# A change to a kernel

A Trainium2 kernel in raw Bass. Each change is traced through the code before it is run; then its result is given, and at the end why.

## The inputs

From the reference program:

~~~python
D_MODEL = 1024
BATCH = 1
SEQ = 512
DEPTH = 2
HEAD_DIM = 64
A_HEADS = 6
A_PATTERNS = ((128, 1), (512, 4), (2048, 16))
B_HEADS = 6
C_Q_HEADS = 6
C_KV_HEADS = 2
C_GROUP = C_Q_HEADS // C_KV_HEADS
C_WINDOW = 128
N_BRANCHES = 3
A_WIDTH = A_HEADS * HEAD_DIM
B_WIDTH = B_HEADS * HEAD_DIM
C_Q_WIDTH = C_Q_HEADS * HEAD_DIM
C_KV_WIDTH = C_KV_HEADS * HEAD_DIM
IN_SIZES = (A_WIDTH, A_WIDTH, A_WIDTH, B_WIDTH, B_WIDTH, B_WIDTH, B_HEADS,
            C_Q_WIDTH, C_KV_WIDTH, C_KV_WIDTH, N_BRANCHES * D_MODEL)
IN_COLS = sum(IN_SIZES)
BLOCK = 128
ROPE_THETA = 10000.0
RMS_EPS = 1e-6
NEG_INF = -1e30
PEER_HEADS = 8
PEER_DK = 256
PEER_DK_HALF = PEER_DK // 2
N_KEYS = 128
N_EXPERTS = N_KEYS * N_KEYS
PEER_TOPK = 16
PEER_CHUNK = 128
kernel_name = "hybrid_dilated_fox_swasink_peer"
_drawn_inputs = setup_inputs
def setup_inputs(seed: int = 0) -> dict:
    key = jax.random.key(seed)
    ks = jax.random.split(key, 18)
    f32 = jnp.float32
    def nrm(k, shape, scale):
        return jax.random.normal(k, shape, f32) * scale
    return {
        "x": nrm(ks[0], (BATCH, SEQ, D_MODEL), 1.0),
        "positions": jnp.broadcast_to(jnp.arange(SEQ, dtype=jnp.int32), (BATCH, SEQ)),
        "norm1_g": 1.0 + nrm(ks[1], (DEPTH, D_MODEL), 0.05),
        "w_in": nrm(ks[2], (DEPTH, D_MODEL, IN_COLS), D_MODEL ** -0.5),
        "b_forget": 2.0 + nrm(ks[3], (DEPTH, B_HEADS), 0.5),
        "sinks": nrm(ks[4], (DEPTH, C_Q_HEADS), 0.5),
        "b_gate": nrm(ks[5], (DEPTH, N_BRANCHES, D_MODEL), 0.1),
        "w_br_a": nrm(ks[6], (DEPTH, A_WIDTH, D_MODEL), A_WIDTH ** -0.5),
        "w_br_b": nrm(ks[7], (DEPTH, B_WIDTH, D_MODEL), B_WIDTH ** -0.5),
        "w_br_c": nrm(ks[8], (DEPTH, C_Q_WIDTH, D_MODEL), C_Q_WIDTH ** -0.5),
        "w_out": nrm(ks[9], (DEPTH, D_MODEL, D_MODEL), D_MODEL ** -0.5),
        "norm2_g": 1.0 + nrm(ks[10], (DEPTH, D_MODEL), 0.05),
        "peer_wq": nrm(ks[11], (DEPTH, D_MODEL, PEER_HEADS * PEER_DK), D_MODEL ** -0.5),
        "peer_k1": nrm(ks[12], (DEPTH, N_KEYS, PEER_DK_HALF), PEER_DK_HALF ** -0.5),
        "peer_k2": nrm(ks[13], (DEPTH, N_KEYS, PEER_DK_HALF), PEER_DK_HALF ** -0.5),
        "peer_u": nrm(ks[14], (DEPTH, N_EXPERTS, D_MODEL), D_MODEL ** -0.5),
        "peer_v": nrm(ks[15], (DEPTH, N_EXPERTS, D_MODEL), PEER_HEADS ** -0.5),
        "final_g": 1.0 + nrm(ks[16], (D_MODEL,), 0.05),
    }
def setup_inputs(seed=0):
    import zlib
    import numpy as np
    out = dict(_drawn_inputs(seed))
    spreads = {}
    factors = {'sinks': 5.131}
    for name, (base, spread) in spreads.items():
        noise = np.random.default_rng([zlib.crc32(name.encode()), seed]).standard_normal(out[name].shape)
        drawn = base * np.exp(spread * noise) if base else spread * noise
        out[name] = __import__('jax').numpy.asarray(drawn.astype(out[name].dtype))
    for name, factor in factors.items():
        out[name] = (out[name] * factor).astype(out[name].dtype)
    return out
~~~

## The kernel

This version passes the check below. Parts that the changes do not touch are left out, as marked.

~~~python
from contextlib import ExitStack
import numpy as np
import concourse.bass as bass
from concourse import mybir
ALU = mybir.AluOpType
ACT = mybir.ActivationFunctionType
F32 = mybir.dt.float32
F32R = mybir.dt.float32r
I32 = mybir.dt.int32
U32 = mybir.dt.uint32
AX = mybir.AxisListType
P = 128
T, D = 512, 1024
NT, NK = T // P, D // P
DH = 64
HEADS = 6
HP = HEADS // 2
TOPK = 16
PH = 8
RMS_EPS = 1e-6
SCALE = DH ** -0.5
MASKED = -1e30 / SCALE
CW = 2048
KV_CHUNKS, KV_COLS = 2, 4 * DH
PROJ_CHUNKS, PROJ_PARTS, PROJ_COLS = 4, 2, 454
F_COL, QA_COL, VA_COL = 0, 2 * HEADS, 2 * HEADS + 5 * P
OUT_PARTS = 2
EARLY, EARLY_CHUNKS = 4, 2
C_ATT, C_MRG, C_OUT, C_WQ, C_U, C_V = KV_CHUNKS + HP * PROJ_CHUNKS, NK * 3, 4, PH, 64, 64
P_MRG = C_ATT // 2
P_OUT = P_MRG + C_MRG // 2
P_WQ = P_OUT + C_OUT // 2
P_U = P_WQ + C_WQ // 2
P_V = P_U + C_U // 2
PAIRS = P_V + C_V // 2
BRANCHES = 3
TRANSPOSED = [(QA_COL, 0, "q"), (QA_COL + P, 0, "k"), (QA_COL + 2 * P, 2, "q"), (None, 2, "k"),
              (QA_COL + 3 * P, 1, "q"), (QA_COL + 4 * P, 1, "k")]
HB, F_BANK = (0, 1, 2, 4, 5, 6), 3
F_ROWS = 32 * (HP - 1) + 4
STEPS = [(br, qi) for br in (0, 2, 1) for qi in range(NT)]
NW = len(STEPS)
NU = 2 * NW
NG = NW // NT
PROJ_BANK = 4
TURN_BANK, O_BANK, GATE_BANK = 2, 3, 4
OUT_BANK = (2, 3, 0, 1), (4, 5, 6, 7)
PRE_SLOTS = 2
SLOTS = PRE_SLOTS + 2 * NW
FILLED = SLOTS - 1
PROJ_GROUPS = PROJ_CHUNKS * NT * NK // 2
EARLY_GROUPS, EARLY_FIRST, EARLY_LAST = EARLY * NK, 3, 5
SPLIT_HI_AT, SPLIT_LO_AT = {0: 0, 3: 1, 6: 2, 9: 3}, {1: 0, 4: 1, 7: 2, 10: 3}
LAST_HI_AT, LAST_LO_AT = {0: 0, 7: 1}, {1: 0, 8: 1}
EVICT_AT = {4: [(0, 0), (0, 1)], 5: [(0, 2)], 6: [(0, 3)], 10: [(1, 0)], 11: [(1, 1)], 12: [(1, 2), (1, 3)]}
ROPE_AT = (8, 9, 11)
FIND_STEPS = 18
EXP_STEP, IDX_STEP = 8, 13
NEAR, FAR = 4, 4
CANDS = NEAR * TOPK + (TOPK - NEAR) * FAR
NDT = NT - 1
TD = NDT * P
ROWED = NT - 1
E = 32
TU = TD - E
KQ = P // E
E_TILE, E_ROWS = NDT - 1, slice(P - E, P)
G_RING, G_PER_STEP, G_TOK = 4, 3, 4
GROUPS = TD // G_TOK
G_STEPS = GROUPS // G_PER_STEP
J_G = FIND_STEPS // 2
J_TAIL = J_G + G_STEPS // 2
SLICE = 32
SLICES = TD // SLICE
PER_SLICE = SLICE // G_TOK
V_LOADS, I_PER_LOAD = 16, 8
V_CHUNKS = C_V // V_LOADS
NR = 7
ROW_OPS = E + 2 * P
G_ROWS, TAIL_STEPS = 3, C_U - FIND_STEPS - G_STEPS
ROWS_IN_G = G_ROWS * (G_STEPS - 1)
FIRST_ROWS = 96
U_ROW_OPS = E + FIRST_ROWS
TAIL_ROWS = U_ROW_OPS - ROWS_IN_G
V_ROW_OPS = ROW_OPS - U_ROW_OPS
V_ROW_CHUNKS = C_V - 2
E_GELU, E_WEIGH, E_TURN, E_COPY = 12, 14, 20, 24
OH_ACT = (1, 2)
HALF = CW // 2
HALVED = range(2, FIND_STEPS)
GATE_PARTS = 4
FIRST_PAIR, REST_PAIR = 0, 8
TWO_PI = 2 * np.pi
ROUND = 1.5 * 2.0 ** 23
PI_PARTS = (6.28125, 0.00193500518798828125, TWO_PI - 6.28125 - 0.00193500518798828125)
PI_BELOW = float(np.nextafter(np.float32(np.pi), np.float32(0)))
def wait_alone(eng, sem, value, passed):
    eng.wait_ge(sem, value)
    eng.sem_inc(passed, 1)
class Count:
    def __init__(self, sem):
        self.sem, self.n = sem, 0
    def __call__(self, ins):
        ins.then_inc(self.sem, 1)
        self.n += 1
        return self.n
class Chain:
    def __init__(self, eng, sem, before, per, passed=None):
        self.eng, self.sem, self.before, self.per, self.n = eng, sem, before, per, 0
        self.passed = passed
# ... lines 111 to 117 left out
    def end(self):
        assert self.n == self.per, (self.n, self.per)
def bc(ap, axis, n):
    ap = ap.unsqueeze(axis)
    shape = list(ap.shape)
    shape[axis] = n
    return ap.broadcast_to(shape)
def early_groups(i):
    if i <= PRE_SLOTS:
        return EARLY_FIRST * i
    spread = EARLY_GROUPS - EARLY_FIRST * PRE_SLOTS - EARLY_LAST
    return EARLY_GROUPS if i > SLOTS else EARLY_FIRST * PRE_SLOTS + spread * (i - PRE_SLOTS) // (SLOTS - PRE_SLOTS)
def merge_chunk(M):
    return EARLY_CHUNKS + M // 2 if M < EARLY else M
def blocks(br, qi):
    return list(range(max(0, qi - 1) if br == 2 else 0, qi + 1))
def build(nc, a, out):
    DEPTH = a["bgate"].shape[1]
    act_d = nc.dram_tensor("act_d", (C_U, P, 2 * TD), F32, kind="Internal").ap()
    gate_d = nc.dram_tensor("gate_d", (SLICES, P, P * SLICE), F32, kind="Internal").ap()
    with ExitStack() as ctx:
        def sb(name, shape, dt=F32, to=ctx):
            return to.enter_context(nc.sbuf_tensor(name, shape, dt))
        def sem(name):
            return ctx.enter_context(nc.semaphore(name))
        ps = [ctx.enter_context(nc.psum_tensor(f"bank{i}", [P, T], F32)) for i in range(8)]
        h = sb("h", [P, NT, D])
        xT_hi, xT_lo = sb("xT_hi", [P, NK, T], F32R), sb("xT_lo", [P, NK, T], F32R)
        raw = [sb(f"raw{s}", [P, CW]) for s in range(2)]
        hi = [sb(f"hi{s}", [P, CW], F32R) for s in range(2)]
        lo = [sb(f"lo{s}", [P, CW], F32R) for s in range(2)]
        ident, iota = sb("ident_sb", [P, P]), sb("iota_sb", [P, P])
        mask = {0: sb("mask_a", [P, T]), 1: sb("mask_b", [P, T]), 2: sb("mask_c", [P, 2 * P])}
        select = sb("select_sb", [P, 2, P], F32R)
        norm_g = sb("norm_g", [P, 2 * DEPTH, NK])
        final_g = raw[1][:, 0:D]
# ... lines 154 to 157 left out
        cos, sin = sb("cos", [P, NT, 32]), sb("sin", [P, NT, 32])
        pos_i, pos_f = sb("pos_i", [P, NT], I32), sb("pos_f", [P, NT])
        eps, one = sb("eps", [P, 1]), sb("one", [P, 1])
        zero_r = sb("zero_r", [P, T], F32R)
        ss, rms, rstd = sb("ss", [P, NT]), sb("rms", [P, NT]), sb("rstd", [P, NT])
# ... lines 163 to 169 left out
        v_ab = sb("v_ab", [P, NT, 2 * P], to=heads)
# ... lines 171 to 175 left out
        lg = sb("lg", [P, 2, 2, T], to=heads)
# ... lines 177 to 183 left out
        xs = sb("xs", [P, NT, D], to=merge)
# ... lines 185 to 187 left out
        select_in = sb("select_in", [P, 2, P], to=start)
# ... lines 189 to 221 left out
        w_lo, w_hi = sb("w_lo", [P, 2, 2, TD], F32R, weigh), sb("w_hi", [P, 2, 2, TD], F32R, weigh)
        act_in = sb("act_in", [P, 2, 2, TD], to=weigh)
        weigh.close()
        first_in, x_in, consts_in = sem("first_in"), sem("x_in"), sem("consts_in")
        dve_passed, pool_passed, sp_passed, act_passed = (
            sem(n) for n in ("dve_passed", "pool_passed", "sp_passed", "act_passed"))
        raw_in = [sem(f"raw_in{s}") for s in range(2)]
        hi_done, lo_done, w_used = sem("hi_done"), sem("lo_done"), sem("w_used")
        hi0_done, lo0_done = sem("hi0_done"), sem("lo0_done")
        tables_link, tables_ready, angle_ready = sem("tables_link"), sem("tables_ready"), sem("angle_ready")
        zeros_ready = sem("zeros_ready")
        h_done, square_link, rstd_link, xs_done, x_ps, x_hi, x_lo = (
            sem(n) for n in ("h_done", "square_link", "rstd_link", "xs_done", "x_ps", "x_hi", "x_lo"))
        kv_flat = kv[:].rearrange("p t m c d -> p t (m c d)")
# ... lines 236 to 262 left out
        final_in, out_ready, stored = sem("final_in"), sem("out_ready"), sem("stored")
        CR = 2
        first_loads = [(pos_i, a["pos"]), (sin, a["inv_freq"]), (select_in, a["select"])]
        x_loads = [(h, a["x"]), (ident, a["ident"]), (norm_g, a["norm_g"])]
        loads = [(iota, a["iota"]), (mask[0], a["mask_a"]), (mask[1], a["mask_b"]), (mask[2], a["mask_c"]),
                 (bgate, a["bgate"]), (bforget, a["bforget"]), (sink, a["sink"]),
                 (keysT, a["keysT"])]
        CONSTS = 16 * len(loads)
        block = ctx.enter_context(nc.Block())
        @block.sync
        def _(sp):
            for dst, src in first_loads:
                sp.dma_start(dst[:], src).then_inc(first_in, 16)
            for dst, src in x_loads:
                sp.dma_start(dst[:], src).then_inc(x_in, 16)
            def load_raw(p, s):
                sp.wait_ge(lo_done, 2 * p + s + 1)
                sp.dma_start(raw[s][:], a["stream"][2 * p + s]).then_inc(raw_in[s], 16)
            for l in range(DEPTH):
                lp, done = l * PAIRS, l * C_V
                def load_act(j, s):
                    wait_alone(sp, act_out[s], 16 * (l * (C_U // 2) + j) + 16, sp_passed)
                    sp.wait_ge(w_done, done + 2 * j + s + 1)
                    sp.dma_start(act_in[:, s].rearrange("p i t -> p (i t)"), act_d[2 * j + s]).then_inc(act_ld[s], 16)
                def load_gates(v, slot):
                    cols = bass.ds(v * I_PER_LOAD * SLICE, I_PER_LOAD * SLICE)
                    sp.wait_ge(prod_done, done + V_CHUNKS * v - V_CHUNKS)
                    sp.dma_start(gate_in[:, slot].rearrange("p q i t -> p q (i t)"),
                                 gate_d[:, :, cols].rearrange("q j f -> j q f")).then_inc(gate_ld[slot], 16)
                def first_gates(v, part):
                    cols = slice(v * I_PER_LOAD * SLICE, (v + 1) * I_PER_LOAD * SLICE)
                    q = slice(part * SLICES // GATE_PARTS, (part + 1) * SLICES // GATE_PARTS)
                    sp.dma_start(gate_in[:, v, q].rearrange("p q i t -> p q (i t)"),
                                 gate_d[q, :, cols].rearrange("q j f -> j q f")).then_inc(gate_ld[v], 16)
                def v_loads(v, slot, last=False):
                    for c in range(V_CHUNKS):
                        load_raw(lp + P_V + v * V_CHUNKS // 2 + c // 2, c % 2)
                        load_act(v * V_CHUNKS // 2 + c // 2, c % 2)
                        if c == 1 and not last:
                            load_gates(v + 1, 1 - slot)
                def load_weights(first, end):
                    with sp.Fori(first, end) as j:
                        for s in range(2):
                            load_raw(lp + j, s)
                load_weights(0, P_V - 5)
                for s in range(2):
                    wait_alone(sp, gate_out[s], 16 * (SLICES // 2) * (l + 1), sp_passed)
                wait_alone(sp, g_ev, GROUPS * (l + 1) + G_RING, sp_passed)
                for j in range(2 * GATE_PARTS):
                    first_gates(j // GATE_PARTS, j % GATE_PARTS)
                    load_raw(lp + P_V - 5 + j // 2, j % 2)
                wait_alone(sp, g_ps, GROUPS * (l + 1) + G_RING, sp_passed)
                for s in range(2):
                    load_act(0, s)
# ... lines 317 to 327 left out
                v_loads(V_LOADS - 1, 1, last=True)
            sp.wait_ge(lo_done, 2 * DEPTH * PAIRS + CR)
            sp.dma_start(final_g, a["final_g"]).then_inc(final_in, 16)
            for tt in range(NT):
                sp.wait_ge(out_ready, tt + 1)
                sp.dma_start(out[tt], xs[:, tt]).then_inc(stored, 16)
            sp.wait_ge(stored, 16 * NT)
        @block.gpsimd
        def _(pool):
            pool.memset(zero_r[:].bitcast(F32), 0.0).then_inc(zeros_ready, 1)
            for dst, src in loads:
                pool.dma_start(dst[:], src).then_inc(consts_in, 16)
            for l in range(DEPTH):
                lp = l * PAIRS
                with pool.Fori(0, HP) as hp:
                    b = l * HP + hp
                    wait_alone(pool, proj_ev, 2 * NT * b + 2 * NT, pool_passed)
                    wait_alone(pool, pv_done, NW * b + 1, pool_passed)
                    pool.tensor_copy(v_ab[:], proj[:, :, VA_COL:VA_COL + 2 * P]).then_inc(v_copied, 1)
                def split_lo(p, s):
                    pool.wait_ge(hi_done, 2 * p + s + 1)
                    pool.tensor_tensor(lo[s][:], raw[s][:], hi[s][:].bitcast(F32), ALU.subtract).then_inc(lo_done, 1)
                wait_alone(pool, out_ps, OUT_PARTS * (NT - 1) * l + 1, pool_passed)
                pool.dma_start(x_row[:], a["norm_rows"][l]).then_inc(norm_in, 16)
                wait_alone(pool, lo_done, 2 * (lp + P_WQ) + 1 + CR, pool_passed)
                split_lo(lp + P_WQ, 1)
                with pool.Fori(1, C_WQ // 2 + 1) as j:
                    for s in range(2):
                        split_lo(lp + P_WQ + j, s)
                for c in HALVED:
                    s = c % 2
                    for i in range(2):
                        half = slice(i * HALF, (i + 1) * HALF)
                        if i == 0:
                            pool.wait_ge(hi0_done, len(HALVED) * l + c - 1)
                        else:
                            pool.wait_ge(hi_done, 2 * (lp + P_U) + c + 1)
                        pool.tensor_tensor(lo[s][:, half], raw[s][:, half], hi[s][:, half].bitcast(F32),
                                           ALU.subtract).then_inc(lo_done if i else lo0_done, 1)
                split_lo(lp + P_U + J_G, 0)
                wait_alone(pool, ids_done, 2 * l + 2, pool_passed)
                for n in range(ROW_OPS):
                    N, k = ROW_OPS * l + n, (n - E) % P
                    if N >= NR:
                        wait_alone(pool, row_done, N - NR + 1, pool_passed)
                    which = ids_e[:, n:n + 1] if n < E else ids[:, k:k + 1]
                    pool.indirect_dma_start(rows[:, N % NR], None, a["u_rows" if n < E + P else "v_rows"],
                                            bass.IndirectOffsetOnAxis(which, 0)
                                            ).then_inc(rows_in[N % NR], 16)
        @block.scalar
        def _(act):
            def split_hi(p, s):
                act.wait_ge(raw_in[s], 16 * p + 16)
                act.wait_ge(w_used, 2 * p + s + 1)
                act.activation(hi[s][:], raw[s][:], ACT.Copy).then_inc(hi_done, 1)
            def ahead(p, s):
                split_hi(p + s, 1 - s)
            def tile(tt):
                return slice(tt * P, tt * P + P)
            act.sem_inc(q_ev, CR)
            act.sem_inc(sc_ev, CR)
            act.sem_inc(gelu0, 1)
            act.sem_inc(idx_ev, 1)
            act.sem_inc(gelu1, 1)
            act.sem_inc(g_ev, G_RING)
            act.wait_ge(first_in, 16 * len(first_loads))
            act.activation(select[:], select_in[:], ACT.Copy)
            act.wait_ge(angle_ready, 1)
            act.activation(sin[:], sin[:], ACT.Sin)
            act.activation(cos[:], cos[:], ACT.Sin).then_inc(tables_ready, 1)
            def squares(q):
                act.activation(rms[:, 0:1], eps[:], ACT.Sqrt)
                link = Chain(act, square_link, 2 * NT * q, 2 * NT)
                for tt in range(NT):
                    act.wait_ge(h_done, NT * q + tt + 1)
                    link(act.activation(xs[:, tt], h[:, tt], ACT.Square, accum_out=ss[:, tt:tt + 1]))
                    link(act.activation(rms[:, tt:tt + 1], ss[:, tt:tt + 1], ACT.Sqrt, scale=1.0 / D, bias=eps[:, 0:1]))
                link.end()
            def x_split_hi(q):
                for k in range(NK):
                    act.wait_ge(x_ps, NK * q + k + 1)
                    act.activation(xT_hi[:, k], ps[k][:], ACT.Copy, scale=norm_g[:, q, k:k + 1]).then_inc(x_hi, 1)
            for l in range(DEPTH):
                lp = l * PAIRS
                squares(2 * l)
                split_hi(lp, 0)
                x_split_hi(2 * l)
                act.wait_ge(consts_in, CONSTS)
                for s in range(KV_CHUNKS):
                    ahead(lp, s)
                act.wait_ge(w_used, 2 * lp + KV_CHUNKS + CR)
                for tt in range(NT):
                    for copy in range(2):
# ... lines 421 to 423 left out
                def proj_evict(b, r, tt):
# ... lines 425 to 428 left out
                    else:
                        act.wait_ge(w_used, 2 * (lp + KV_CHUNKS // 2 + (b - l * HP) * (PROJ_CHUNKS // 2) + r) + 2 + CR)
                    act.activation(proj[:, tt, r * PROJ_COLS:(r + 1) * PROJ_COLS],
                                   ps[PROJ_BANK + tt][:, 0:PROJ_COLS], ACT.Copy).then_inc(proj_ev, 1)
# ... lines 433 to 480 left out
                def tasks(hp, w, last):
                    at = LAST_HI_AT if last else SPLIT_HI_AT
                    if w in at:
                        c = at[w]
                        ahead(lp + KV_CHUNKS // 2 + (hp + 1) * (PROJ_CHUNKS // 2) + c // 2, c % 2)
                def o_hi_split(b, hp, g):
                    act.wait_ge(pv_done, NW * b + NT * g + NT + 1)
                    act.activation(oT_hi[:, bass.ds(hp * 3 + STEPS[NT * g][0], 1), :].rearrange("p o t -> p (o t)"),
                                   ps[O_BANK][:], ACT.Copy).then_inc(o_hi, 1)
# ... lines 490 to 510 left out
                def q_evac(n, s):
                    act.wait_ge(w_used, 2 * (lp + P_WQ) + n + 1 + CR)
                    act.wait_ge(sc_ps, l * PH + n + 1)
                    for half in range(2):
                        last = act.activation(qhT[:, s, half], ps[2 * s + half][:], ACT.Copy)
                    last.then_inc(q_ev, 1)
                def s_evac(n, s):
                    act.wait_ge(sc_ps, l * PH + n + 1 + CR)
                    for half in range(2):
                        last = act.activation(scores[:, n, half], ps[4 + 2 * s + half][:].rearrange("p (a n) -> p a n", a=NT), ACT.Copy)
                    last.then_inc(sc_ev, 1)
# ... lines 522 to 543 left out
                def store_act(j, s):
                    wait_alone(act, gelu0, l * C_U + 2 * j + s + 2, act_passed)
                    act.wait_ge(gelu1, l * C_U + 2 * j + s + 2)
                    act.dma_start(act_d[2 * j + s], act_s[:, s].rearrange("p i t -> p (i t)")).then_inc(act_out[s], 16)
# ... lines 548 to 581 left out
                def store_gates(w):
                    act.wait_ge(g_ev, l * GROUPS + (w + 1) * PER_SLICE + G_RING)
                    act.dma_start(gate_d[w], gate_s[:, w % 2].rearrange("p i t -> p (i t)")).then_inc(gate_out[w % 2], 16)
# ... lines 585 to 611 left out
                def weights_hi(k, s):
                    act.wait_ge(prod_done, l * C_V + k + 1)
                    act.wait_ge(w_used, 2 * (lp + P_V) + k + 1)
                    act.activation(w_hi[:, s], act_in[:, s], ACT.Copy).then_inc(w_hi_done, 1)
# ... lines 616 to 622 left out
                def gelu_rows(first, end):
                    act.wait_ge(row_done, ROW_OPS * l + E + end)
                    act.activation(w_row[:, first:end], act_row[:, first:end], ACT.Gelu).then_inc(row_gelu, 1)
                def v_steps(j, last_pair=False):
                    for s in range(2):
                        if not (last_pair and s == 1):
                            ahead(lp + P_V + j, s)
                            weights_hi(2 * j + s + 1, 1 - s)
# ... lines 631 to 634 left out
                with act.Fori(REST_PAIR, C_V // 2 - 1) as j:
                    v_steps(j)
                v_steps(C_V // 2 - 1, True)
            squares(2 * DEPTH)
        @block.vector
        def _(dve):
            def split_lo(p, s):
                dve.wait_ge(hi_done, 2 * p + s + 1)
                dve.tensor_tensor(lo[s][:], raw[s][:], hi[s][:].bitcast(F32), ALU.subtract).then_inc(lo_done, 1)
            def ahead(p, s):
                split_lo(p + s, 1 - s)
            dve.sem_inc(lo_done, CR)
            dve.sem_inc(o_lo, 1)
            dve.sem_inc(gated, CR)
            dve.sem_inc(w_done, CR)
            link = Chain(dve, tables_link, 0, 12)
            dve.memset(eps[:], RMS_EPS)
            dve.wait_ge(zeros_ready, 1)
            link(dve.memset(one[:], 1.0))
            dve.wait_ge(first_in, 16 * len(first_loads))
            link(dve.tensor_copy(pos_f[:], pos_i[:]))
            link(dve.tensor_tensor(sin[:], bc(pos_f[:], 2, 32), sin[:], ALU.mult))
            turns = lg[:, 0, 0, 0:P].rearrange("p (a b) -> p a b", a=NT)
            link(dve.tensor_scalar(turns, sin[:], 1.0 / TWO_PI, ROUND, ALU.mult, ALU.add))
            link(dve.tensor_scalar(turns, turns, ROUND, None, ALU.subtract))
            for c in PI_PARTS:
                link(dve.scalar_tensor_tensor(out=sin[:], in0=turns, scalar=-c, in1=sin[:], op0=ALU.mult, op1=ALU.add))
            link(dve.tensor_scalar(sin[:], sin[:], -PI_BELOW, PI_BELOW, ALU.max, ALU.min))
            link(dve.tensor_scalar(turns, sin[:], TWO_PI / 4, -TWO_PI, ALU.is_gt, ALU.mult))
            link(dve.scalar_tensor_tensor(out=cos[:], in0=sin[:], scalar=TWO_PI / 4, in1=turns, op0=ALU.add, op1=ALU.add))
            link(dve.tensor_scalar(cos[:], cos[:], -PI_BELOW, PI_BELOW, ALU.max, ALU.min))
            link.end()
            dve.sem_inc(angle_ready, 1)
            dve.wait_ge(x_in, 16 * len(x_loads))
            dve.sem_inc(h_done, NT)
            def row_scale(q, tt):
                dve.wait_ge(square_link, 2 * NT * q + 2 * tt + 2)
                dve.reciprocal(rstd[:, tt:tt + 1], rms[:, tt:tt + 1]).then_inc(rstd_link, 1)
                dve.wait_ge(rstd_link, NT * q + tt + 1)
            def x_split_lo(q, chunk=None):
                for tt in range(NT):
                    row_scale(q, tt)
                    dve.tensor_scalar(xs[:, tt], h[:, tt], rstd[:, tt:tt + 1], None, ALU.mult).then_inc(xs_done, 1)
                if chunk is not None:
                    split_lo(chunk, 0)
                for k in range(NK):
                    dve.wait_ge(x_hi, NK * q + k + 1)
                    dve.scalar_tensor_tensor(out=xT_lo[:, k], in0=ps[k][:], scalar=norm_g[:, q, k:k + 1],
                                             in1=xT_hi[:, k].bitcast(F32), op0=ALU.mult, op1=ALU.subtract).then_inc(x_lo, 1)
            def o_split_lo(b, hp, g):
                o = bass.ds(hp * 3 + STEPS[NT * g][0], 1)
                dve.wait_ge(o_hi, NG * b + g + 1)
                dve.tensor_tensor(oT_lo[:, o, :].rearrange("p o t -> p (o t)"), ps[O_BANK][:],
                                  oT_hi[:, o, :].rearrange("p o t -> p (o t)").bitcast(F32),
                                  ALU.subtract).then_inc(o_lo, 1)
            found, looked = Count(topk_link), Count(look_link)
            for l in range(DEPTH):
                lp = l * PAIRS
                x_split_lo(2 * l, lp)
                dve.wait_ge(consts_in, CONSTS)
                if l == 0:
                    dve.tensor_scalar(sink[:], sink[:], -1.0, None, ALU.mult).then_inc(sink_link, 1)
                    dve.wait_ge(sink_link, 1)
                def rotate(link, rot, n, op):
                    ts = slice(op // 6 * 2, op // 6 * 2 + 2)
                    t1, t2 = rot[:, ts, :, 0], rot[:, ts, :, 1]
# ... lines 701 to 703 left out
                                        (t2, t2, c_b, ALU.mult), (t1, t1, t2s, ALU.subtract), (t2, t2, t1s, ALU.add))[op % 6]
                    link(dve.tensor_tensor(dst, a_, b_, how))
                for s in range(KV_CHUNKS):
                    ahead(lp, s)
                dve.wait_ge(kv_ev, l + 1)
                dve.wait_ge(tables_ready, 1)
                link = Chain(dve, kv_link, 12 * l, 12, passed=dve_passed)
                keys = kv[:, :, 0:2].rearrange("p t m c (x d) -> p t (m c) x d", x=2)
# ... lines 712 to 823 left out
                for n in range(C_OUT):
                    s = n % 2
                    ahead(lp + P_OUT + n // 2, s)
                    for tt in range(NT if s else 0):
# ... lines 828 to 833 left out
                        last = dve.tensor_tensor(hv, hv, ps[OUT_BANK[r][tt]][:], ALU.add)
                        if r == OUT_PARTS - 1:
                            last.then_inc(h_done, 1)
                dve.wait_ge(h_done, NT * (2 * l + 2))
                x_split_lo(2 * l + 1)
                dve.wait_ge(norm_in, 16 * (l + 1))
                dve.wait_ge(xs_done, NT * (2 * l + 2))
                dve.memset(act_s[:, :, :, TU:TD], 1.0)
                dve.tensor_tensor(x_row[:], x_row[:], xs[:, ROWED], ALU.mult).then_inc(x_row_done, 1)
                dve.wait_ge(x_row_done, l + 1)
                def top16(rows, src, v, i, rest):
                    at = {}
                    for r in rows:
# ... lines 847 to 950 left out
                def weigh_rows(part, first, end):
                    dve.wait_ge(row_gelu, 2 * l + part + 1)
                    dve.tensor_tensor(w_row[:, first:end], w_row[:, first:end], g_row[:, first:end],
                                      ALU.mult).then_inc(row_weighed, 1)
                    dve.wait_ge(row_weighed, 2 * l + part + 1)
# ... lines 956 to 1007 left out
                        n += 1
                assert n == ROW_OPS
                dve.wait_ge(row_done, ROW_OPS * (l + 1))
                for tt in range(NDT):
                    dve.wait_ge(y_ps, NDT * l + tt + 1)
                    for nh in range(2):
                        hv = h[:, tt, nh * T:(nh + 1) * T]
                        last = dve.tensor_tensor(hv, hv, ps[2 * tt + nh][:], ALU.add)
                    last.then_inc(h_done, 2 if tt == NDT - 1 else 1)
            dve.wait_ge(final_in, 16)
            for tt in range(NT):
                row_scale(2 * DEPTH, tt)
                dve.scalar_tensor_tensor(out=xs[:, tt], in0=h[:, tt], scalar=rstd[:, tt:tt + 1], in1=final_g,
                                         op0=ALU.mult, op1=ALU.mult).then_inc(out_ready, 1)
        @block.tensor
        def _(pe):
            pe.sem_inc(w_used, CR)
            pe.sem_inc(sc_ps, CR)
            pe.sem_inc(idx_ps, 1)
            pe.sem_inc(g_ps, G_RING)
            pe.sem_inc(pv_done, 1)
            pe.wait_ge(x_in, 16 * len(x_loads))
            pe.wait_ge(zeros_ready, 1)
            def take(p, s):
                pe.wait_ge(lo_done, 2 * p + s + 1 + CR)
            def product(dst, a_, b_, first, last):
                pe.matmul(dst, a_[0], b_[0], start=first, stop=False)
                pe.matmul(dst, a_[0], b_[1], start=False, stop=False)
                return pe.matmul(dst, a_[1], b_[0], start=False, stop=last)
            def chunk(s, width, k):
                return [x[:, 0:k * width].rearrange("p (k c) -> p k c", k=k) for x in (hi[s], lo[s])]
            def at(pair, *ix):
                return [x[(slice(None), *ix)] for x in pair]
            xT = (xT_hi, xT_lo)
            def tile(tt):
                return slice(tt * P, tt * P + P)
            def x_transposes(q, busy):
                for tt in range(NT):
                    pe.wait_ge(xs_done, NT * q + tt + 1)
                    for k in range(NK):
                        if tt == 0 and busy is None and k == 0:
                            pe.wait_ge(h_done, NT * q + NT)
                        if tt == 0 and busy is not None and k > busy:
                            pe.wait_ge(h_done, NT * q + k - busy + 1)
                        last = pe.transpose(ps[k][:, tile(tt)], xs[:, tt, tile(k)], ident[:])
                        if tt == NT - 1:
                            last.then_inc(x_ps, 1)
            with pe.Fori(0, DEPTH) as l:
                lp = l * PAIRS
                x_transposes(2 * l, None)
                pe.wait_ge(consts_in, CONSTS)
                for s in range(KV_CHUNKS):
                    take(lp, s)
                    w = chunk(s, KV_COLS, NK // 2)
                    for tt in range(NT):
                        for k in range(NK // 2):
                            if tt == 0:
                                pe.wait_ge(x_lo, NK * 2 * l + s * NK // 2 + k + 1)
                            last = product(ps[tt][:, 0:KV_COLS], at(xT, s * NK // 2 + k, tile(tt)), at(w, k),
                                           s == 0 and k == 0, s == 1 and k == NK // 2 - 1)
                    last.then_inc(w_used, 1)
                def proj_groups(hp, first, end, beside=None):
                    b = l * HP + hp
                    for g in range(first, end):
# ... lines 1072 to 1229 left out
                        if s == 1 and tt < NT - 1:
                            last.then_inc(out_ps, 1)
                    last.then_inc(w_used, 1)
                x_transposes(2 * l + 1, 4)
                def queries(j, s, first=False):
                    take(lp + P_WQ + j, s)
                    pe.wait_ge(q_ev, l * PH + 2 * j + s + 1)
                    w = chunk(s, 256, NK)
                    for half in range(2):
                        for k in range(NK):
                            if first:
                                pe.wait_ge(x_lo, NK * (2 * l + 1) + max(k, half) + 1)
                            last = product(ps[2 * s + half][:], at(w, k, tile(half)), at(xT, k), k == 0, k == NK - 1)
                    last.then_inc(w_used, 1)
# ... lines 1244 to 1253 left out
                def q_steps(j, last_pair):
                    for s in range(2):
                        if not (last_pair and s == 1):
                            queries(j + s, 1 - s)
                        key_scores(j, s)
# ... lines 1259 to 1328 left out
                def v_steps(j, last_pair):
                    for s in range(2):
                        take(lp + P_V + j, s)
                        pe.wait_ge(w_done, l * C_V + 2 * j + s + 1 + CR)
                        if not (last_pair and s == 1):
                            for tt in range(NDT):
                                last = weighted(s, tt)
                            last.then_inc(w_used, 1)
# ... lines 1337 to 1356 left out
    select = np.zeros((P, 2, P))
# ... lines 1358 to 1364 left out
def layout(x, positions, norm1_g, w_in, b_forget, sinks, b_gate, w_br_a, w_br_b, w_br_c, w_out, norm2_g,
           peer_wq, peer_k1, peer_k2, peer_u, peer_v, final_g):
    depth = w_in.shape[0]
    A = HEADS * DH
# ... lines 1369 to 1373 left out
    stream = np.zeros((depth * 2 * PAIRS, P, CW), np.float32)
# ... lines 1375 to 1378 left out
        both = np.concatenate([w[:, :, at[name]:at[name] + 2 * DH] for name in ("kc", "vc")], axis=2)
        both = both.reshape(KV_CHUNKS, NK // 2, P, KV_COLS).transpose(0, 2, 1, 3)
# ... lines 1381 to 1414 left out
    forget[:, 0:4, :depth] = np.tile(b_forget.reshape(depth, HP, 2).transpose(1, 2, 0), (1, 2, 1))
# ... lines 1416 to 1432 left out
def kernel(**inputs):
# ... lines 1434 to 1437 left out
    aps = {k: nc.dram_tensor(f"in_{k}", v.shape, mybir.dt.from_np(v.dtype), kind="ExternalInput").ap()
           for k, v in arrays.items()}
    out = nc.dram_tensor("out", (NT, P, D), F32, kind="ExternalOutput").ap()
# ... lines 1441 to 1444 left out
~~~

## The check

Each version is built for the chip and then run in the instruction-level simulator with its race detector on. The run must end, and the outputs must be finite and agree with the reference within bounds. A version can fail by a data race, a semaphore race, a deadlock, NaN or inf, wrong values, a read of memory that it has not written, or a refusal by the build. The simulator fills memory that was never written with NaN and refuses most reads of bytes that still belong to an earlier tile. The race detector takes semaphore waits and drains, with what follows from them, as order. Queue order serves between TensorE's matmuls and transposes, except in the row-tile case below; on another engine it does not order a compute instruction's write after an earlier compute instruction's read, whatever the distance. It also counts as data races, when nothing orders them, two engines on one PSUM bank and 32-partition quadrant, reads included; two matmuls from different row tiles of one tiling mode into one bank and quadrant; and two Pool instructions in which different Q7 cores both read or both write the same 16 partitions, the cores being counted from each operand's start partition. A wait on an engine's compute instruction covers its earlier compute instructions. Most reads of SBUF or PSUM bytes last written under another tensor's name are refused, padding included.

## Change 1, to the kernel above

~~~diff
--- before.py
+++ after.py
@@ -22,6 +22,7 @@
 MASKED = -1e30 / SCALE
 CW = 2048
 KV_CHUNKS, KV_COLS = 2, 4 * DH
+KVW = NK // 2 * KV_COLS
 PROJ_CHUNKS, PROJ_PARTS, PROJ_COLS = 4, 2, 454
 F_COL, QA_COL, VA_COL = 0, 2 * HEADS, 2 * HEADS + 5 * P
 OUT_PARTS = 2
@@ -54,6 +55,8 @@
 LAST_HI_AT, LAST_LO_AT = {0: 0, 7: 1}, {1: 0, 8: 1}
 EVICT_AT = {4: [(0, 0), (0, 1)], 5: [(0, 2)], 6: [(0, 3)], 10: [(1, 0)], 11: [(1, 1)], 12: [(1, 2), (1, 3)]}
 ROPE_AT = (8, 9, 11)
+X_TILES = (3, 0, 1, 2), (0, 1, 2, 3)
+X_BANKS = ((6, 7, 0, 1), (2, 3), (4, 5), ()), ((0, 1, 2, 3, 4), (5,), (6,), (7,))
 FIND_STEPS = 18
 EXP_STEP, IDX_STEP = 8, 13
 NEAR, FAR = 4, 4
@@ -222,14 +225,15 @@
         w_lo, w_hi = sb("w_lo", [P, 2, 2, TD], F32R, weigh), sb("w_hi", [P, 2, 2, TD], F32R, weigh)
         act_in = sb("act_in", [P, 2, 2, TD], to=weigh)
         weigh.close()
-        first_in, x_in, consts_in = sem("first_in"), sem("x_in"), sem("consts_in")
+        first_in, ident_in, consts_in = sem("first_in"), sem("ident_in"), sem("consts_in")
+        x_in = [sem(f"x_in{t}") for t in range(NT)]
         dve_passed, pool_passed, sp_passed, act_passed = (
             sem(n) for n in ("dve_passed", "pool_passed", "sp_passed", "act_passed"))
         raw_in = [sem(f"raw_in{s}") for s in range(2)]
         hi_done, lo_done, w_used = sem("hi_done"), sem("lo_done"), sem("w_used")
         hi0_done, lo0_done = sem("hi0_done"), sem("lo0_done")
         tables_link, tables_ready, angle_ready = sem("tables_link"), sem("tables_ready"), sem("angle_ready")
-        zeros_ready = sem("zeros_ready")
+        zeros_ready, eps_ready = sem("zeros_ready"), sem("eps_ready")
         h_done, square_link, rstd_link, xs_done, x_ps, x_hi, x_lo = (
             sem(n) for n in ("h_done", "square_link", "rstd_link", "xs_done", "x_ps", "x_hi", "x_lo"))
         kv_flat = kv[:].rearrange("p t m c d -> p t (m c d)")
@@ -263,7 +267,7 @@
         final_in, out_ready, stored = sem("final_in"), sem("out_ready"), sem("stored")
         CR = 2
         first_loads = [(pos_i, a["pos"]), (sin, a["inv_freq"]), (select_in, a["select"])]
-        x_loads = [(h, a["x"]), (ident, a["ident"]), (norm_g, a["norm_g"])]
+        ident_loads = [(ident, a["ident"]), (norm_g, a["norm_g"])]
         loads = [(iota, a["iota"]), (mask[0], a["mask_a"]), (mask[1], a["mask_b"]), (mask[2], a["mask_c"]),
                  (bgate, a["bgate"]), (bforget, a["bforget"]), (sink, a["sink"]),
                  (keysT, a["keysT"])]
@@ -271,10 +275,8 @@
         block = ctx.enter_context(nc.Block())
         @block.sync
         def _(sp):
-            for dst, src in first_loads:
-                sp.dma_start(dst[:], src).then_inc(first_in, 16)
-            for dst, src in x_loads:
-                sp.dma_start(dst[:], src).then_inc(x_in, 16)
+            for tt in X_TILES[0]:
+                sp.dma_start(h[:, tt], a["x"][:, tt]).then_inc(x_in[tt], 16)
             def load_raw(p, s):
                 sp.wait_ge(lo_done, 2 * p + s + 1)
                 sp.dma_start(raw[s][:], a["stream"][2 * p + s]).then_inc(raw_in[s], 16)
@@ -304,7 +306,10 @@
                     with sp.Fori(first, end) as j:
                         for s in range(2):
                             load_raw(lp + j, s)
-                load_weights(0, P_V - 5)
+                for s in range(KV_CHUNKS):
+                    sp.wait_ge(lo_done, 2 * lp + s + 1)
+                    sp.dma_start(raw[s][:, 0:KVW], a["stream"][2 * lp + s, :, 0:KVW]).then_inc(raw_in[s], 16)
+                load_weights(KV_CHUNKS // 2, P_V - 5)
                 for s in range(2):
                     wait_alone(sp, gate_out[s], 16 * (SLICES // 2) * (l + 1), sp_passed)
                 wait_alone(sp, g_ev, GROUPS * (l + 1) + G_RING, sp_passed)
@@ -328,12 +333,14 @@
                 v_loads(V_LOADS - 1, 1, last=True)
             sp.wait_ge(lo_done, 2 * DEPTH * PAIRS + CR)
             sp.dma_start(final_g, a["final_g"]).then_inc(final_in, 16)
-            for tt in range(NT):
-                sp.wait_ge(out_ready, tt + 1)
+            for i, tt in enumerate(X_TILES[0]):
+                sp.wait_ge(out_ready, i + 1)
                 sp.dma_start(out[tt], xs[:, tt]).then_inc(stored, 16)
             sp.wait_ge(stored, 16 * NT)
         @block.gpsimd
         def _(pool):
+            for dst, src in first_loads:
+                pool.dma_start(dst[:], src).then_inc(first_in, 16)
             pool.memset(zero_r[:].bitcast(F32), 0.0).then_inc(zeros_ready, 1)
             for dst, src in loads:
                 pool.dma_start(dst[:], src).then_inc(consts_in, 16)
@@ -376,30 +383,29 @@
                                             ).then_inc(rows_in[N % NR], 16)
         @block.scalar
         def _(act):
-            def split_hi(p, s):
+            def split_hi(p, s, n=CW):
                 act.wait_ge(raw_in[s], 16 * p + 16)
                 act.wait_ge(w_used, 2 * p + s + 1)
-                act.activation(hi[s][:], raw[s][:], ACT.Copy).then_inc(hi_done, 1)
-            def ahead(p, s):
-                split_hi(p + s, 1 - s)
+                act.activation(hi[s][:, 0:n], raw[s][:, 0:n], ACT.Copy).then_inc(hi_done, 1)
+            def ahead(p, s, n=CW):
+                split_hi(p + s, 1 - s, n)
             def tile(tt):
                 return slice(tt * P, tt * P + P)
+            for dst, src in ident_loads:
+                act.dma_start(dst[:], src).then_inc(ident_in, 16)
             act.sem_inc(q_ev, CR)
             act.sem_inc(sc_ev, CR)
             act.sem_inc(gelu0, 1)
             act.sem_inc(idx_ev, 1)
             act.sem_inc(gelu1, 1)
             act.sem_inc(g_ev, G_RING)
-            act.wait_ge(first_in, 16 * len(first_loads))
-            act.activation(select[:], select_in[:], ACT.Copy)
-            act.wait_ge(angle_ready, 1)
-            act.activation(sin[:], sin[:], ACT.Sin)
-            act.activation(cos[:], cos[:], ACT.Sin).then_inc(tables_ready, 1)
             def squares(q):
                 act.activation(rms[:, 0:1], eps[:], ACT.Sqrt)
                 link = Chain(act, square_link, 2 * NT * q, 2 * NT)
-                for tt in range(NT):
-                    act.wait_ge(h_done, NT * q + tt + 1)
+                for i, tt in enumerate(X_TILES[q % 2]):
+                    if q == 0:
+                        act.wait_ge(x_in[tt], 16)
+                    act.wait_ge(h_done, NT * q + i + 1)
                     link(act.activation(xs[:, tt], h[:, tt], ACT.Square, accum_out=ss[:, tt:tt + 1]))
                     link(act.activation(rms[:, tt:tt + 1], ss[:, tt:tt + 1], ACT.Sqrt, scale=1.0 / D, bias=eps[:, 0:1]))
                 link.end()
@@ -409,12 +415,21 @@
                     act.activation(xT_hi[:, k], ps[k][:], ACT.Copy, scale=norm_g[:, q, k:k + 1]).then_inc(x_hi, 1)
             for l in range(DEPTH):
                 lp = l * PAIRS
-                squares(2 * l)
-                split_hi(lp, 0)
+                if l == 0:
+                    act.wait_ge(eps_ready, 1)
+                    squares(0)
+                    split_hi(lp, 0, KVW)
+                    act.wait_ge(ident_in, 16 * len(ident_loads))
                 x_split_hi(2 * l)
                 act.wait_ge(consts_in, CONSTS)
                 for s in range(KV_CHUNKS):
-                    ahead(lp, s)
+                    ahead(lp, s, CW if s else KVW)
+                if l == 0:
+                    act.wait_ge(first_in, 16 * len(first_loads))
+                    act.activation(select[:], select_in[:], ACT.Copy)
+                    act.wait_ge(angle_ready, 1)
+                    act.activation(sin[:], sin[:], ACT.Sin)
+                    act.activation(cos[:], cos[:], ACT.Sin).then_inc(tables_ready, 1)
                 act.wait_ge(w_used, 2 * lp + KV_CHUNKS + CR)
                 for tt in range(NT):
                     for copy in range(2):
@@ -635,48 +650,52 @@
                 with act.Fori(REST_PAIR, C_V // 2 - 1) as j:
                     v_steps(j)
                 v_steps(C_V // 2 - 1, True)
-            squares(2 * DEPTH)
+                if l + 1 < DEPTH:
+                    split_hi(lp + PAIRS, 0, KVW)
+                squares(2 * l + 2)
         @block.vector
         def _(dve):
-            def split_lo(p, s):
+            def split_lo(p, s, n=CW):
                 dve.wait_ge(hi_done, 2 * p + s + 1)
-                dve.tensor_tensor(lo[s][:], raw[s][:], hi[s][:].bitcast(F32), ALU.subtract).then_inc(lo_done, 1)
-            def ahead(p, s):
-                split_lo(p + s, 1 - s)
+                dve.tensor_tensor(lo[s][:, 0:n], raw[s][:, 0:n], hi[s][:, 0:n].bitcast(F32), ALU.subtract).then_inc(lo_done, 1)
+            def ahead(p, s, n=CW):
+                split_lo(p + s, 1 - s, n)
             dve.sem_inc(lo_done, CR)
             dve.sem_inc(o_lo, 1)
             dve.sem_inc(gated, CR)
             dve.sem_inc(w_done, CR)
-            link = Chain(dve, tables_link, 0, 12)
-            dve.memset(eps[:], RMS_EPS)
-            dve.wait_ge(zeros_ready, 1)
-            link(dve.memset(one[:], 1.0))
-            dve.wait_ge(first_in, 16 * len(first_loads))
-            link(dve.tensor_copy(pos_f[:], pos_i[:]))
-            link(dve.tensor_tensor(sin[:], bc(pos_f[:], 2, 32), sin[:], ALU.mult))
-            turns = lg[:, 0, 0, 0:P].rearrange("p (a b) -> p a b", a=NT)
-            link(dve.tensor_scalar(turns, sin[:], 1.0 / TWO_PI, ROUND, ALU.mult, ALU.add))
-            link(dve.tensor_scalar(turns, turns, ROUND, None, ALU.subtract))
-            for c in PI_PARTS:
-                link(dve.scalar_tensor_tensor(out=sin[:], in0=turns, scalar=-c, in1=sin[:], op0=ALU.mult, op1=ALU.add))
-            link(dve.tensor_scalar(sin[:], sin[:], -PI_BELOW, PI_BELOW, ALU.max, ALU.min))
-            link(dve.tensor_scalar(turns, sin[:], TWO_PI / 4, -TWO_PI, ALU.is_gt, ALU.mult))
-            link(dve.scalar_tensor_tensor(out=cos[:], in0=sin[:], scalar=TWO_PI / 4, in1=turns, op0=ALU.add, op1=ALU.add))
-            link(dve.tensor_scalar(cos[:], cos[:], -PI_BELOW, PI_BELOW, ALU.max, ALU.min))
-            link.end()
-            dve.sem_inc(angle_ready, 1)
-            dve.wait_ge(x_in, 16 * len(x_loads))
             dve.sem_inc(h_done, NT)
-            def row_scale(q, tt):
-                dve.wait_ge(square_link, 2 * NT * q + 2 * tt + 2)
+            dve.memset(eps[:], RMS_EPS).then_inc(eps_ready, 1)
+            def angles():
+                link = Chain(dve, tables_link, 0, 12)
+                dve.wait_ge(zeros_ready, 1)
+                link(dve.memset(one[:], 1.0))
+                dve.wait_ge(first_in, 16 * len(first_loads))
+                link(dve.tensor_copy(pos_f[:], pos_i[:]))
+                link(dve.tensor_tensor(sin[:], bc(pos_f[:], 2, 32), sin[:], ALU.mult))
+                turns = v_ab[:, 0, 0:P].rearrange("p (a b) -> p a b", a=NT)
+                link(dve.tensor_scalar(turns, sin[:], 1.0 / TWO_PI, ROUND, ALU.mult, ALU.add))
+                link(dve.tensor_scalar(turns, turns, ROUND, None, ALU.subtract))
+                for c in PI_PARTS:
+                    link(dve.scalar_tensor_tensor(out=sin[:], in0=turns, scalar=-c, in1=sin[:], op0=ALU.mult, op1=ALU.add))
+                link(dve.tensor_scalar(sin[:], sin[:], -PI_BELOW, PI_BELOW, ALU.max, ALU.min))
+                link(dve.tensor_scalar(turns, sin[:], TWO_PI / 4, -TWO_PI, ALU.is_gt, ALU.mult))
+                link(dve.scalar_tensor_tensor(out=cos[:], in0=sin[:], scalar=TWO_PI / 4, in1=turns, op0=ALU.add, op1=ALU.add))
+                link(dve.tensor_scalar(cos[:], cos[:], -PI_BELOW, PI_BELOW, ALU.max, ALU.min))
+                link.end()
+                dve.sem_inc(angle_ready, 1)
+            def row_scale(q, i):
+                tt = X_TILES[q % 2][i]
+                dve.wait_ge(square_link, 2 * NT * q + 2 * i + 2)
                 dve.reciprocal(rstd[:, tt:tt + 1], rms[:, tt:tt + 1]).then_inc(rstd_link, 1)
-                dve.wait_ge(rstd_link, NT * q + tt + 1)
-            def x_split_lo(q, chunk=None):
-                for tt in range(NT):
-                    row_scale(q, tt)
+                dve.wait_ge(rstd_link, NT * q + i + 1)
+                if q < 2 * DEPTH:
                     dve.tensor_scalar(xs[:, tt], h[:, tt], rstd[:, tt:tt + 1], None, ALU.mult).then_inc(xs_done, 1)
-                if chunk is not None:
-                    split_lo(chunk, 0)
+                else:
+                    dve.wait_ge(final_in, 16)
+                    dve.scalar_tensor_tensor(out=xs[:, tt], in0=h[:, tt], scalar=rstd[:, tt:tt + 1], in1=final_g,
+                                             op0=ALU.mult, op1=ALU.mult).then_inc(out_ready, 1)
+            def x_split_lo(q):
                 for k in range(NK):
                     dve.wait_ge(x_hi, NK * q + k + 1)
                     dve.scalar_tensor_tensor(out=xT_lo[:, k], in0=ps[k][:], scalar=norm_g[:, q, k:k + 1],
@@ -690,7 +709,11 @@
             found, looked = Count(topk_link), Count(look_link)
             for l in range(DEPTH):
                 lp = l * PAIRS
-                x_split_lo(2 * l, lp)
+                if l == 0:
+                    for i in range(NT):
+                        row_scale(0, i)
+                    split_lo(lp, 0, KVW)
+                x_split_lo(2 * l)
                 dve.wait_ge(consts_in, CONSTS)
                 if l == 0:
                     dve.tensor_scalar(sink[:], sink[:], -1.0, None, ALU.mult).then_inc(sink_link, 1)
@@ -704,7 +727,9 @@
                                         (t2, t2, c_b, ALU.mult), (t1, t1, t2s, ALU.subtract), (t2, t2, t1s, ALU.add))[op % 6]
                     link(dve.tensor_tensor(dst, a_, b_, how))
                 for s in range(KV_CHUNKS):
-                    ahead(lp, s)
+                    ahead(lp, s, CW if s else KVW)
+                if l == 0:
+                    angles()
                 dve.wait_ge(kv_ev, l + 1)
                 dve.wait_ge(tables_ready, 1)
                 link = Chain(dve, kv_link, 12 * l, 12, passed=dve_passed)
@@ -834,7 +859,9 @@
                         last = dve.tensor_tensor(hv, hv, ps[OUT_BANK[r][tt]][:], ALU.add)
                         if r == OUT_PARTS - 1:
                             last.then_inc(h_done, 1)
-                dve.wait_ge(h_done, NT * (2 * l + 2))
+                            if tt > 0:
+                                row_scale(2 * l + 1, tt - 1)
+                row_scale(2 * l + 1, NT - 1)
                 x_split_lo(2 * l + 1)
                 dve.wait_ge(norm_in, 16 * (l + 1))
                 dve.wait_ge(xs_done, NT * (2 * l + 2))
@@ -1008,17 +1035,17 @@
                         n += 1
                 assert n == ROW_OPS
                 dve.wait_ge(row_done, ROW_OPS * (l + 1))
+                dve.sem_inc(h_done, 1)
+                if l + 1 < DEPTH:
+                    split_lo(lp + PAIRS, 0, KVW)
                 for tt in range(NDT):
                     dve.wait_ge(y_ps, NDT * l + tt + 1)
                     for nh in range(2):
                         hv = h[:, tt, nh * T:(nh + 1) * T]
                         last = dve.tensor_tensor(hv, hv, ps[2 * tt + nh][:], ALU.add)
-                    last.then_inc(h_done, 2 if tt == NDT - 1 else 1)
-            dve.wait_ge(final_in, 16)
-            for tt in range(NT):
-                row_scale(2 * DEPTH, tt)
-                dve.scalar_tensor_tensor(out=xs[:, tt], in0=h[:, tt], scalar=rstd[:, tt:tt + 1], in1=final_g,
-                                         op0=ALU.mult, op1=ALU.mult).then_inc(out_ready, 1)
+                    last.then_inc(h_done, 1)
+                    row_scale(2 * l + 2, tt)
+                row_scale(2 * l + 2, NDT)
         @block.tensor
         def _(pe):
             pe.sem_inc(w_used, CR)
@@ -1026,7 +1053,7 @@
             pe.sem_inc(idx_ps, 1)
             pe.sem_inc(g_ps, G_RING)
             pe.sem_inc(pv_done, 1)
-            pe.wait_ge(x_in, 16 * len(x_loads))
+            pe.wait_ge(ident_in, 16 * len(ident_loads))
             pe.wait_ge(zeros_ready, 1)
             def take(p, s):
                 pe.wait_ge(lo_done, 2 * p + s + 1 + CR)
@@ -1041,28 +1068,30 @@
             xT = (xT_hi, xT_lo)
             def tile(tt):
                 return slice(tt * P, tt * P + P)
-            def x_transposes(q, busy):
-                for tt in range(NT):
-                    pe.wait_ge(xs_done, NT * q + tt + 1)
-                    for k in range(NK):
-                        if tt == 0 and busy is None and k == 0:
-                            pe.wait_ge(h_done, NT * q + NT)
-                        if tt == 0 and busy is not None and k > busy:
-                            pe.wait_ge(h_done, NT * q + k - busy + 1)
+            def x_transposes(q, half):
+                opened = []
+                for i, tt in enumerate(X_TILES[half]):
+                    pe.wait_ge(xs_done, NT * q + i + 1)
+                    if half == 0 and i < NDT:
+                        pe.wait_ge(h_done, NT * q + i + 2)
+                    for e in X_TILES[half][:i]:
+                        for k in X_BANKS[half][i]:
+                            pe.transpose(ps[k][:, tile(e)], xs[:, e, tile(k)], ident[:])
+                    opened += X_BANKS[half][i]
+                    for k in sorted(opened):
                         last = pe.transpose(ps[k][:, tile(tt)], xs[:, tt, tile(k)], ident[:])
-                        if tt == NT - 1:
+                        if i == NT - 1:
                             last.then_inc(x_ps, 1)
             with pe.Fori(0, DEPTH) as l:
                 lp = l * PAIRS
-                x_transposes(2 * l, None)
+                x_transposes(2 * l, 0)
                 pe.wait_ge(consts_in, CONSTS)
                 for s in range(KV_CHUNKS):
                     take(lp, s)
                     w = chunk(s, KV_COLS, NK // 2)
-                    for tt in range(NT):
-                        for k in range(NK // 2):
-                            if tt == 0:
-                                pe.wait_ge(x_lo, NK * 2 * l + s * NK // 2 + k + 1)
+                    for k in range(NK // 2):
+                        pe.wait_ge(x_lo, NK * 2 * l + s * NK // 2 + k + 1)
+                        for tt in range(NT):
                             last = product(ps[tt][:, 0:KV_COLS], at(xT, s * NK // 2 + k, tile(tt)), at(w, k),
                                            s == 0 and k == 0, s == 1 and k == NK // 2 - 1)
                     last.then_inc(w_used, 1)
@@ -1230,7 +1259,7 @@
                         if s == 1 and tt < NT - 1:
                             last.then_inc(out_ps, 1)
                     last.then_inc(w_used, 1)
-                x_transposes(2 * l + 1, 4)
+                x_transposes(2 * l + 1, 1)
                 def queries(j, s, first=False):
                     take(lp + P_WQ + j, s)
                     pe.wait_ge(q_ev, l * PH + 2 * j + s + 1)
~~~

### Trace

1. Hunks in order.
- Constants: `KVW` = 4·256 = 1024; `X_TILES` and `X_BANKS` give tile and bank orders.
- Semaphores: `x_in` becomes four, plus `ident_in` and `eps_ready`.
- SP: h is loaded per tile; chunks 0 and 1 of a layer load 1024 columns; the store order is changed.
- Pool: issues `first_loads`.
- ACT: issues the ident and norm_g loads; narrower `split_hi`; table work moved after the KV chunks; `squares` in `X_TILES` order, moved to the layer's end.
- DVE: `angles()` moved, with `turns` now in `v_ab`; `row_scale` also scales; the layer end raises `h_done` in new places.
- PE: `x_transposes` by bank lists; KV matmul loops swapped to k outside, tt inside.

2. Start-up. Can it stall? DVE does `dve.sem_inc(h_done, NT)` and then the eps memset with `eps_ready`. ACT waits `eps_ready` 1, then for i=0 (tile 3) `x_in[3]` 16 and `h_done` 1, for i=3 (tile 2) `h_done` 4. All are given. The links give `square_link` 2, 4, 6, 8, and `row_scale(0, i)` waits `2 * i + 2`: 2, 4, 6, 8. The tile comes from the same list, so rms and rstd columns match. DVE's read of `h[:, tt]` is ordered through ACT's `x_in` wait. Each semaphore serves one h load.

3. PE transposes, q=0. i=0 opens banks 6,7,0,1 for tile 3. i=1 opens 2,3, first transposing tile 3 there, then tile 0 in all six. i=2 opens 4,5, catching up tiles 3 and 0. i=3 does tile 2 in banks 0..7 sorted, each raising `x_ps`, so bank k gives k+1. ACT waits `NK * q + k + 1`. Every bank holds all four 128-column tiles before its increment.

4. Is norm_g loaded when read? ACT waits `ident_in` 32 before `x_split_hi(0)`, and DVE reaches it through `x_hi`. PE waits `ident_in` too. This closes.

5. Narrow chunks. `chunk(s, KV_COLS, NK // 2)` reads columns 0:4·256 = 1024, exactly `KVW`. `ahead(lp, 0, KVW)` splits chunk 1; `ahead(lp, 1, CW)` splits pair lp+1 slot 0, a full chunk, which `load_weights(1, ...)` loads in full. `raw_in[s]` for pair lp still rises by 16. Nothing reads an unwritten tail.

6. `x_split_lo(0)` on DVE. For k=0..7 it waits `x_hi` ≥ k+1, reads `ps[k][:]` and raises `x_lo` to k+1. ACT's `x_split_hi` also reads `ps[k][:]`. So bank 1 is read by ACT before `x_hi` 2 and by DVE before `x_lo` 2.

7. The swapped KV loop, l=0, s=0. PE first waits `consts_in`, then `take(lp, 0)`: `lo_done` ≥ 3. That is the initial CR=2 plus `split_lo(lp, 0, KVW)`, which DVE issues before `x_split_lo`, so it says nothing about bank reads. At k=0 the only further wait is `x_lo` ≥ 1. Then tt runs 0,1,2,3 with `product(ps[tt][:, 0:KV_COLS], ...)`.
- tt=0 writes bank 0: DVE has read it, and ACT before that.
- tt=1 writes bank 1 columns 0:256 with start=True. The last read of bank 1 is DVE's k=1, covered only by `x_lo` ≥ 2. PE asks for that at k=1, after this write.
- tt=2 and tt=3 write banks 2 and 3, whose reads are covered by `x_lo` 3 and 4, asked for at k=2 and k=3.

8. Did the removed form have the same gap? There tt=0 ran all k=0..3 with waits `x_lo` 1,2,3,4 on bank 0 alone, and only then did tt=1 touch bank 1. The swap removes exactly that cover.

9. Could another wait order bank 1? `consts_in` comes from Pool's loads, independent of DVE's reads. The earlier `xs_done` and `h_done` waits precede the transposes. The ACT/DVE reads wait for `x_ps` through the transposes, not for the matmul. So DVE's and ACT's reads of bank 1 and PE's write of it are unordered. Same bytes (columns 0:256, all partitions) and the same bank × quadrants on two engines: the Trainium skill's PSUM page says such overlap raises a collision on the chip and must be guarded by semaphore per bank. A slow `consts_in` may hide it in values in layer 0, but gives no order; in layer 1 `x_lo` ≥ 17 leaves the same gap with the constants already in.

10. Chunk s=1: k=0 waits `x_lo` 5 and writes banks 0..3 only. Those reads are then past. No further gap there.

11. Second norm. In the out loop DVE does `row_scale(2 * l + 1, tt - 1)` after adding tile tt. `xs_done` for i=0 follows the adds of tiles 0 and 1, so banks 4 and 5 are read; PE opens 0..4. i=1 opens 5, i=2 opens 6 after tile 2's and 3's adds respectively, i=3 opens 7. `h_done` for tile tt-1 is raised before ACT's square needs it, so no cycle shows.

12. Layer end. `dve.sem_inc(h_done, 1)` comes after the `row_done` wait and releases tile 3. Tile 0's adds raise it to NT·q+2, which PE wants at i=0 before banks 0 and 1; i=1 wants +3 for banks 2,3; i=2 wants +4 for 4,5. `split_lo(lp + PAIRS, 0, KVW)` needs ACT's `split_hi` of that chunk, issued before `squares`. On the last layer `final_in` follows `lo_done` 2·DEPTH·PAIRS+CR, already reached. No deadlock appears.

13. `turns` in `v_ab`: written before it is read under that name, ahead of Pool's copy, which waits on projections. The exact address overlap of `v_ab` is in left-out allocation lines, as are the bodies between; no verdict rests on them.

14. Weighing. The start-up, the bank lists and the narrowed chunks trace through. The swapped KV loop lets PE write banks 1 to 3 with only bank 0's read awaited, on every schedule unordered. Wrong values could follow, but the race should be met first. The forecast is a data race on PSUM bank 1 in the first KV product.

Verdict before the run: it fails with a data race (chance of passing: 4 in 100).

### Result

The version failed with a data race.

~~~text
PsumBankConflict: PSUM bank conflict (core 0): PE WRITE(bank1) and the earlier Activation READ(bank1) both use PSUM bank 1, partitions 0-31, and nothing orders them: the earlier instruction is Activation instruction #14 and engine PE is only synchronized with Activation instructions through #13.
Prior Instruction I-4022 : ACT Activation wait:S[x_ps]>=2 out=[dt.float32r@xT_hi_set+512:[[4096, 128], [1, 512]]] in=[dt.float32@bank1_set:[[512, 128], [1, 512]], 0, dt.float32@norm_g_set+1:[[32, 128], [1, 1]], 0] func=ActivationFunctionType.Copy  update:S[x_hi]++1
Current Instruction I-16444 :  PE Matmult out=[dt.float32@bank1_set:[[512, 128], [1, 256]]] in=[dt.float32r@hi0_set:[[2048, 128], [1, 256]], dt.float32r@xT_hi_set+128:[[4096, 128], [1, 128]]] start_tensor_calc=True stop_tensor_calc=False tile_size=(128, 128) tile_position=(0, 0) 
~~~

## Trying a fix

Steps 7 and 9 found this fault: PE instruction I-16444 writes bank 1 after awaiting only `x_lo` 1, while ACT instruction I-4022, woken by `x_ps` 2, still reads it. Each bank's first KV write must await that bank's `x_lo` count; banks 2 and 3 share the slip.

~~~diff
--- before.py
+++ after.py
@@ -1093,4 +1093,6 @@
                         pe.wait_ge(x_lo, NK * 2 * l + s * NK // 2 + k + 1)
                         for tt in range(NT):
+                            if s == 0 and k == 0 and tt > 0:
+                                pe.wait_ge(x_lo, NK * 2 * l + tt + 1)
                             last = product(ps[tt][:, 0:KV_COLS], at(xT, s * NK // 2 + k, tile(tt)), at(w, k),
                                            s == 0 and k == 0, s == 1 and k == NK // 2 - 1)
~~~

In each layer the first write to bank tt now follows `x_lo` tt+1. That increment comes from DVE's read of the bank, itself after ACT's through `x_hi`, so both reads are ordered. DVE needs nothing from the KV products to raise `x_lo` to 4, so no cycle arises, and no count changes. The remaining risk is a hidden second fault, chiefly where `select_in`, `v_ab` and `xs` overlap in left-out allocations, or at the earlier release of tile 3. Chance of passing: 82 in 100.

The patched version passed the check.

The run confirms that waiting for `x_lo` tt+1 before each bank's first write orders it after both readers; the patched version was not run on a chip. The patch cures the fault. It gives up an overlap: all k=1 to 3 products of the first chunk now follow `x_lo` 4. The forecast's overlap of `select_in`, `v_ab` and `xs` was a guess at left-out lines. The layer-end hunk was not tested alone.

## Why change 1 failed

One PSUM bank and quadrant on two engines without order is a data race, by the check and its message. The Trainium skill's PSUM page has it for the chip too, with collisions giving status 1004 and wrong read data. Before the change, the tt=0 pass took all four `x_lo` waits on bank 0 before touching `ps[1]`. A chip is exposed as well: the matmul may also overwrite transposed x before DVE subtracts from it. That was not run.

The trace in hindsight. The forecast was right. Steps 7, 8 and 9 decided it and hold; layer 1's first wait recounts to 8·2·1+0+0+1 = 17.

Step 7 names DVE's read as the last one; the message reports ACT's read of the same bank, which step 9 includes.

The patched version keeps the start-up, bank-list, narrow-chunk and layer-end code of steps 2 to 6, 11 and 12, so its pass agrees with those closings in the simulator, though no hunk was tested alone. Step 13 left the placement of `v_ab` open as unprinted, and the pass found no fault there. The trace named no second fault.

To carry over. When a matmul loop is swapped so that the bank index runs innermost, check for each PSUM bank and quadrant that the waits passed before the first write there order it after every other engine's earlier reads and writes there; the wait for the operand slice may not cover them.
